# A change to a kernel

A Trainium2 kernel in Tile. Each change is traced through the code before it is run; then its result is given, and at the end why.

## The reference

~~~python
import numpy as np
def setup_inputs():
    batch, seq, dim = (32, 512, 2048)
    return {'x': np.random.randn(batch, seq, dim).astype(np.float32)}
def reference(x: np.ndarray) -> np.ndarray:
    half_dim = x.shape[-1] // 2
    x1, x2 = (x[..., :half_dim].copy(), x[..., half_dim:].copy())
    silu_x1 = x1 * (1 / (1 + np.exp(-x1)))
    return (silu_x1 * x2).astype(np.float32)
import numpy as _np_drawn
_drawn = setup_inputs
def setup_inputs():
    _np_drawn.random.seed(145520721)
    return _drawn()
~~~

## The kernel

This version passes the check below.

~~~python
from contextlib import ExitStack
import concourse.bass as bass
import concourse.tile as tile
from concourse import bass_utils, mybir
from concourse._compat import with_exitstack
@with_exitstack
def kernel_body(
    ctx: ExitStack,
    tc: tile.TileContext,
    x: bass.AP,
    out: bass.AP,
):
    nc = tc.nc
    P = nc.NUM_PARTITIONS
    x_flat = x.flatten_outer_dims()
    out_flat = out.flatten_outer_dims()
    num_rows, in_cols = x_flat.shape
    half = in_cols // 2
    dt = x_flat.dtype
    K = 8
    FIRST = [2] * (K // 2)
    LAST = [2, 3, 3]
    OPENING = [
        (slice(0, None, 4), slice(None)),
        (slice(2, None, 4), slice(None)),
        (slice(1, None, 2), slice(None)),
    ]
    RUN = 2
    n_tiles = num_rows // (P * K)
    pool = ctx.enter_context(tc.tile_pool(name="pool", bufs=1))
    xts = [pool.tile([P, K, in_cols], dt, name=f"xt{b}") for b in range(2)]
    ots = [pool.tile([P, K, half], dt, name=f"ot{b}") for b in range(2)]
    def view(flat, i):
        return flat.rearrange("(g p t k) d -> g t p k d", p=P, t=RUN, k=K)[i // RUN, i % RUN]
    ctx.enter_context(tc.manual_schedule(engines={mybir.EngineType.Activation, mybir.EngineType.DVE}))
    sent = []
    loads, stores, silus, muls = {}, {}, {}, {}
    def implied(later, earlier, reason):
        for x in later:
            for y in earlier:
                tc.declare_no_dep(x, y, reason=reason)
    def earlier(done, i):
        return [ins for j in range(i % 2, i, 2) for ins in done[j]]
    def after(later, first):
        tc.add_manual_dep(
            later,
            first.name,
            mybir.DependencyInfo(mybir.DependencyClass.NoSync, mybir.DependencyReason.DATA),
            reason="order in which the transfers take their semaphores",
        )
    def settle_all_but(n, others):
        rest = nc.sync.nop(nofuse=True)
        for ins in sent[:-n] + others:
            tc.add_manual_dep(
                rest.ins,
                ins.name,
                mybir.DependencyInfo(mybir.DependencyClass.Sync, mybir.DependencyReason.DATA),
                reason="sync sees each earlier transfer land before the last ones",
            )
    def move(queue, out, in_):
        ins = queue.dma_start(out=out, in_=in_).ins
        sent.append(ins)
        return ins
    def load(i):
        loads[i] = [move(nc.sync, xts[i % 2][:], view(x_flat, i))]
        if i >= 2:
            implied(loads[i], earlier(loads, i), "the multiplies that this load awaits came after those loads")
            implied(loads[i], earlier(silus, i), "the multiplies that this load awaits came after those activations")
    def parts(sizes):
        assert sum(sizes) == K
        return [slice(sum(sizes[:n]), sum(sizes[:n + 1])) for n in range(len(sizes))]
    def compute(i, ot, chunks):
        xt = xts[i % 2]
        silus[i], muls[i] = [], []
        for ks in chunks:
            silus[i].append(
                nc.scalar.activation(
                    out=xt[:, ks, :half],
                    in_=xt[:, ks, :half],
                    func=mybir.ActivationFunctionType.Silu,
                ).ins
            )
            muls[i].append(nc.vector.tensor_mul(out=ot[:, ks], in0=xt[:, ks, :half], in1=xt[:, ks, half:]).ins)
        implied(muls[i], loads[i], "each multiply awaits an activation that came after the load")
        if i >= 2:
            implied(silus[i], earlier(silus, i), "the load that this activation awaits came after those activations")
            implied(silus[i], earlier(muls, i), "the load that this activation awaits came after those multiplies")
            implied(muls[i], earlier(muls, i), "the store that this multiply awaits came after those multiplies")
    def store(i, ot, pieces):
        ov = view(out_flat, i)
        stores[i] = [move(nc.scalar, ov[ps, ks], ot[ps, ks]) for ps, ks in pieces]
    ALL = slice(None)
    load(0)
    load(1)
    for i in range(n_tiles):
        ot = ots[i % 2]
        last = i == n_tiles - 1
        compute(i, ot, parts(FIRST if i == 0 else LAST if last else [K]))
        pieces = [(ALL, ALL)]
        if i == 0:
            pieces = OPENING
        elif last:
            pieces = [(ALL, ks) for ks in parts(LAST)]
        load_first = i // 4 % 2
        if load_first and i + 2 < n_tiles:
            load(i + 2)
        store(i, ot, pieces)
        if load_first and i + 2 < n_tiles:
            after(stores[i][0], loads[i + 2][0])
        if not load_first and i + 2 < n_tiles:
            load(i + 2)
            after(loads[i + 2][0], stores[i][-1])
    settle_all_but(1, muls[n_tiles - 1])
_INS = ['x']
_OUTS = [((32, 512, 1024), 'float32')]
def kernel(**inputs):
    import numpy as _np
    import concourse.bacc as _bacc
    import concourse.tile as _tile
    from concourse import mybir as _mybir
    from concourse.bass_utils import run_bass_kernel_spmd as _run
    nc = _bacc.Bacc("TRN2", target_bir_lowering=False, num_devices=1)
    arrays, args = {}, []
    for name in _INS:
        a = _np.ascontiguousarray(inputs[name])
        if a.dtype.kind in "iu":
            a = a.astype(_np.int64)
        arrays[f"in_{name}_dram"] = a
        args.append(nc.dram_tensor(f"in_{name}_dram", a.shape, _mybir.dt.from_np(a.dtype), kind="ExternalInput").ap())
    for i, (shape, dtype) in enumerate(_OUTS):
        dt = _mybir.dt.from_np(_np.dtype(dtype))
        args.append(nc.dram_tensor(f"out_{i}_dram", shape, dt, kind="ExternalOutput").ap())
    with _tile.TileContext(nc) as tc:
        kernel_body(tc, *args)
    r = _run(nc, [arrays], core_ids=[0])
    got = tuple(r.results[0][f"out_{i}_dram"] for i in range(len(_OUTS)))
    return got[0]
~~~

## The check

Each version is built for the chip and then run in the instruction-level simulator with its race detector on. The run must end, and the outputs must be finite and agree with the reference within bounds. A version can fail by a data race, a semaphore race, a deadlock, NaN or inf, wrong values, a read of memory that it has not written, or a refusal by the build. The simulator fills memory that was never written with NaN and refuses most reads of bytes that still belong to an earlier tile. Tile gives a tile its slot at its first write; tiles of one tag take their slots in the order in which the code first writes them, while other ready work may be reordered; a deadlock over slots is found when the kernel is built.

## Change 1, to the kernel above

~~~diff
--- before.py
+++ after.py
@@ -20,11 +20,6 @@
     K = 8
     FIRST = [2] * (K // 2)
     LAST = [2, 3, 3]
-    OPENING = [
-        (slice(0, None, 4), slice(None)),
-        (slice(2, None, 4), slice(None)),
-        (slice(1, None, 2), slice(None)),
-    ]
     RUN = 2
     n_tiles = num_rows // (P * K)
     pool = ctx.enter_context(tc.tile_pool(name="pool", bufs=1))
@@ -62,7 +57,12 @@
         sent.append(ins)
         return ins
     def load(i):
-        loads[i] = [move(nc.sync, xts[i % 2][:], view(x_flat, i))]
+        xt, xv = xts[i % 2], view(x_flat, i)
+        if i == 1:
+            few = slice(0, K - 1)
+            loads[i] = [move(nc.sync, xt[:, few], xv[:, few])] + lead
+            return
+        loads[i] = [move(nc.sync, xt[:], xv)]
         if i >= 2:
             implied(loads[i], earlier(loads, i), "the multiplies that this load awaits came after those loads")
             implied(loads[i], earlier(silus, i), "the multiplies that this load awaits came after those activations")
@@ -81,7 +81,8 @@
                 ).ins
             )
             muls[i].append(nc.vector.tensor_mul(out=ot[:, ks], in0=xt[:, ks, :half], in1=xt[:, ks, half:]).ins)
-        implied(muls[i], loads[i], "each multiply awaits an activation that came after the load")
+        awaited = loads[i][:-1] if i == 1 else loads[i]
+        implied(muls[i], awaited, "each multiply awaits an activation that came after the load")
         if i >= 2:
             implied(silus[i], earlier(silus, i), "the load that this activation awaits came after those activations")
             implied(silus[i], earlier(muls, i), "the load that this activation awaits came after those multiplies")
@@ -90,6 +91,10 @@
         ov = view(out_flat, i)
         stores[i] = [move(nc.scalar, ov[ps, ks], ot[ps, ks]) for ps, ks in pieces]
     ALL = slice(None)
+    lead = [
+        move(nc.scalar, xts[1][:, K - 1, cols], view(x_flat, 1)[:, K - 1, cols])
+        for cols in (slice(0, half), slice(half, in_cols))
+    ]
     load(0)
     load(1)
     for i in range(n_tiles):
@@ -97,9 +102,7 @@
         last = i == n_tiles - 1
         compute(i, ot, parts(FIRST if i == 0 else LAST if last else [K]))
         pieces = [(ALL, ALL)]
-        if i == 0:
-            pieces = OPENING
-        elif last:
+        if last:
             pieces = [(ALL, ks) for ks in parts(LAST)]
         load_first = i // 4 % 2
         if load_first and i + 2 < n_tiles:
~~~

### Trace

Step 1. The hunks in order.
- Hunk 1 drops `OPENING`, the three partition-strided pieces of the first store.
- Hunk 2: `load(1)` moves only `xt[:, few]` (k 0..6) on sync and sets `loads[1]` to that transfer plus `lead`. Other loads keep the whole tile.
- Hunk 3: for i == 1 the multiplies are declared free of `loads[1][:-1]` only.
- Hunk 4 adds `lead`: two scalar-queue transfers into `xts[1][:, 7, 0:1024]` and `xts[1][:, 7, 1024:2048]`.
- Hunk 5: store 0 becomes one transfer of all of `ot0`.

Step 2. Names, shapes and coverage. `lead` is bound before `load(0)` and `load(1)` run, so the closure finds it. num_rows is 16384, n_tiles is 16 and g is 8. `view(x_flat, 1)` is [128, 8, 2048]; indexed with `[:, K - 1, cols]` it gives [128, 1024], as does `xts[1][:, K - 1, cols]`. The sync part is [128, 7, 2048] on both sides. Rows k 0..6 plus the two halves of k 7 cover the whole of xt1, so silu 1 and multiply 1 read no unwritten byte. Dtypes are equal and there is no transpose, so a transfer from the scalar queue is legal. No tile grows.

Step 3. Does silu 1 wait for everything it reads? It is a single instruction, since `parts([K])` gives slice(0, 8), and it reads and writes `xt[:, 0:8, :1024]`. Its writers are the sync part and `lead[0]`. No `implied` call names `silus[1]` as the later side, because `if i >= 2` is false. Both edges stay, and ACT waits on both semaphores. `lead[1]` starts at element 7*2048+1024 of the row, just past the last element of silu 1, so silu 1 need not wait for it. The earlier place of the leads on the ACT queue proves nothing about landing; the retained edge to `lead[0]` is what orders it.

Step 4. Does multiply 1 see `lead[1]`? It reads `xt[:, 0:8, half:]`. Writers of those bytes are the sync part and `lead[1]`. `awaited = loads[i][:-1] if i == 1 else loads[i]` yields the sync part and `lead[0]`, because `loads[1]` is [sync part, lead 0, lead 1]. Those two are implied by silu 1, which waits for both and which multiply 1 awaits through `in0`. The one transfer silu 1 does not cover, `lead[1]`, is exactly the one removed from the declaration, so its wait is generated on DVE. Had the list stayed whole this would have been a race; `[:-1]` prevents it.

Step 5. Reuse of xt1 by `load(3)`. `earlier(loads, 3)` ranges over j = 1 and includes both leads; those edges are dropped, as are those to silu 1. What remains is the edge to multiply 1, which reads xt1. Is `lead[1]` landed by then? Multiply 1 waits for it directly, and waits for silu 1, which waits for the other two. The chain therefore reaches all three writers. For `load(5)` the list is `loads[1]` and `loads[3]`; multiply 3 follows load 3, which follows multiply 1. A late trip such as `load(15)` extends the same chain. For i = 3 the test in `awaited` is false, and `loads[3]` holds one whole-tile transfer that silu 3 awaits.

Step 6. Store 0. It reads all 128 partitions and all k of ot0, so it needs all four chunk multiplies of `FIRST`; no declaration removes those edges. Multiply 2 overwrites ot0 and awaits store 0, because `implied(muls[i], earlier(muls, i), ...)` drops only the multiplies. The union of the removed pieces was partitions 0 mod 4, 2 mod 4 and odd, which is every partition; the single piece writes the same DRAM bytes. `stores[i][-1]` still exists for `after(loads[2][0], ...)`.

Step 7. Semaphores. There are eight hardware-DMA processors. If they are taken in turn, the order is lead 0, lead 1, load 0, load 1, store 0, load 2, store 1, load 3, then store 2, load 4, store 3, load 5, load 6, store 4. Five transfers precede load 2, as before (two loads and three pieces), so later positions are unchanged.
- Store 2 would share with lead 0: it follows multiply 2, which follows multiply 1 on DVE, which awaits silu 1 and through it lead 0.
- Load 4 would share with lead 1: it awaits multiply 2, later on DVE than multiply 1, which waited for lead 1.
- Store 3 with load 0, and load 5 with load 1: each is issued behind multiply 3, long after silu 0 and silu 1 took those waits.
- Load 6 with store 0: it awaits multiply 4, behind multiply 2, which awaited store 0.

Step 8. No `after` fixes the leads against load 0 and load 1, and sync is not manually scheduled. Could another interleaving break step 7? Any permutation places these four in the first four positions, provided store 0 comes after load 1. All four have landed and been waited for before multiply 1 completes, and the first reusers, store 2, load 4, store 3 and load 5, all come after multiply 2 or multiply 3. Every permutation is covered. Store 0 against load 1 had no printed edge before the change either; if they swap, load 6 would share with load 1 and store 2 through store 3 with the others. Load 6 comes after multiply 4, while load 5 sharing with store 0 comes after multiply 3, itself after multiply 2, which awaited store 0. That is ordered too.

Step 9. Neighbours and the tail. The leads sit ahead of the first activation on ACT and wait on nothing, since xt1 is fresh; no cycle can form through them. DMA waits on full counts of 16, which the Trainium skill's DMA page requires for a landed transfer, are generated by Tile for each retained edge that no earlier wait of the engine already covers. `settle_all_but(1, ...)` takes `sent[:-1]`, which now includes the leads; the total count is unchanged and the last element is still the final store piece. The tail waits only on work already issued.

Step 10. Weighing. No fault was found. The riskiest new access is multiply 1's read of `xt[:, 7, half:]`, which silu 1 does not cover; `awaited = loads[i][:-1] if i == 1 else loads[i]` keeps its wait on `lead[1]`. What remains uncertain is the builder's assignment of semaphores, which is not printed, though the orders tried all hold. The forecast is a pass.

Verdict before the run: it passes the check (chance of passing: 90 in 100).

### Result

The version passed the check. It also gave the right result on a Trainium2 chip.

## Why change 1 passed

A near version failed with a data race:

~~~text
RaceCondition: Single-core race (core 0)
READ(xt1_59) without proper synchronization with prior op WRITE(xt1_59) that updates DMAHW2_49 to 16, but this READ only waited on DMAHW2_49 >= 0. The prior op is SDMA packets on HWDGE queue of Activation (qActDynamicHW) engines 0,1,2,3,4,5,6,7,8,9,10,11,12,13,14,15 (#1 on engine 0).
Prior Instruction I-65 : ACT DMACopy out=[dt.float32@xt1_59_set+15360:[[16384, 128], [1, 1024]]] in=[dt.float32@in_x_dram_set+31744:[[32768, 128], [1, 1024]]] queue=qActDynamicHW mode=Copy oob_is_err=True cce_op=AluOpType.bypass single_packet=False ant_dge_precooked=True  update:S[DMAHW2_49]+=16
[cut]
~~~

From that version to this one:

~~~diff
--- before.py
+++ after.py
@@ -82,5 +82,6 @@
             )
             muls[i].append(nc.vector.tensor_mul(out=ot[:, ks], in0=xt[:, ks, :half], in1=xt[:, ks, half:]).ins)
-        implied(muls[i], loads[i], "each multiply awaits an activation that came after the load")
+        awaited = loads[i][:-1] if i == 1 else loads[i]
+        implied(muls[i], awaited, "each multiply awaits an activation that came after the load")
         if i >= 2:
             implied(silus[i], earlier(silus, i), "the load that this activation awaits came after those activations")
~~~

Silu 1 reads only the first `half` columns of each k row, so it waits for the sync part and `lead[0]` but has no reason to wait for `lead[1]`. Multiply 1 reads `xt[:, ks, half:]` with `ks` covering all eight rows, which includes the bytes that `lead[1]` writes. `awaited = loads[i][:-1] if i == 1 else loads[i]` leaves `lead[1]` out of the declaration, so Tile keeps that wait on the multiply. The later dropping of `earlier(loads, 3)` for `load(3)` also rests on this wait.

The near version passed the whole `loads[i]` to `implied`. Its message names the prior write as I-65, an ACT copy at offset 15360 with 1024 elements. That is 7*2048+1024, so it is `lead[1]`, and the reader "only waited on DMAHW2_49 >= 0", which is no wait at all. The reader's id is cut off; it is likely multiply 1, the only compute that reads those columns of this load.

The rule comes from the code and the message: a compute read's dependence on the load that writes its bytes may be declared away only where another retained wait reaches that same transfer. The DMA skill page supports it, since only the full 16 on a transfer's semaphore says that its data landed.

The trace in hindsight. The forecast was right. Step 4 decided it: it found that silu 1 does not cover `lead[1]` and that `[:-1]` keeps the wait, and it named the race that the near version then showed. Step 7's rotation "lead 0, lead 1, load 0, load 1" was a guess about unprinted builder behaviour. The near version put `lead[1]` on DMAHW2_49, which, if names count from 0, makes it the third transfer taken there, not the second. Step 8 covers that by allowing any order of those four transfers. The pass settles the semaphore doubt of step 10 for the order that was built; the other orders were not run.

To carry over. When a load is split into several transfers and a declaration drops a consumer's waits as implied by another instruction, check for each transfer that the other instruction reads or overwrites that transfer's own bytes. A split by columns can leave one piece that only the consumer itself reads.
